# A change to a kernel

A Trainium2 kernel in Tile. Each change is traced through the code before it is run; then its result is given, and at the end why.

## The inputs

From the reference program:

~~~python
D_MODEL = 1024
BATCH = 1
SEQ = 1024
DEPTH = 1
CHUNK = 64
Q_BLOCK = 128
POOL_WINDOWS = (2, 4, 8, 16)
N_POOL_GROUPS = len(POOL_WINDOWS)
POOL_GROUP_DIM = D_MODEL // 8
POOL_DIM = N_POOL_GROUPS * POOL_GROUP_DIM
N_HEADS = 8
HEAD_DIM = D_MODEL // 16
V_HEAD_DIM = 2 * HEAD_DIM
QK_DIM = N_HEADS * 2 * HEAD_DIM
V_DIM = N_HEADS * V_HEAD_DIM
IN_DIM = POOL_DIM + 2 * QK_DIM + V_DIM
D_FF = 4 * D_MODEL
N_BRANCHES = 2
EPS = 1e-6
kernel_name = "hybrid_pool_diffattn_gated_encoder"
_drawn_inputs = setup_inputs
def setup_inputs(seed: int = 0) -> dict:
    key = jax.random.key(seed)
    ks = jax.random.split(key, 20)
    f32 = jnp.float32
    def nrm(k, shape, fan_in):
        return jax.random.normal(k, shape, f32) * (fan_in ** -0.5)
    def gain(k, shape):
        return 1.0 + 0.05 * jax.random.normal(k, shape, f32)
    return {
        "x": jax.random.normal(ks[0], (BATCH, SEQ, D_MODEL), f32),
        "g_mix": gain(ks[1], (DEPTH, D_MODEL)),
        "w_in": nrm(ks[2], (DEPTH, D_MODEL, IN_DIM), D_MODEL),
        "w_pool_grp": nrm(ks[3], (DEPTH, N_POOL_GROUPS, POOL_GROUP_DIM, POOL_GROUP_DIM), POOL_GROUP_DIM),
        "pool_scale": gain(ks[4], (DEPTH, POOL_DIM)),
        "g_q": gain(ks[5], (DEPTH, HEAD_DIM)),
        "g_k": gain(ks[6], (DEPTH, HEAD_DIM)),
        "lambda_qk": 0.1 * jax.random.normal(ks[7], (DEPTH, 4, HEAD_DIM), f32),
        "g_sub": gain(ks[8], (DEPTH, V_HEAD_DIM)),
        "w_branch_pool": nrm(ks[9], (DEPTH, POOL_DIM, D_MODEL), POOL_DIM),
        "w_branch_attn": nrm(ks[10], (DEPTH, V_DIM, D_MODEL), V_DIM),
        "w_gate": nrm(ks[11], (DEPTH, D_MODEL, N_BRANCHES * D_MODEL), D_MODEL),
        "b_gate": 0.01 * jax.random.normal(ks[12], (DEPTH, N_BRANCHES * D_MODEL), f32),
        "w_out": nrm(ks[13], (DEPTH, D_MODEL, D_MODEL), D_MODEL),
        "g_ffn": gain(ks[14], (DEPTH, D_MODEL)),
        "w_up": nrm(ks[15], (DEPTH, D_MODEL, D_FF), D_MODEL),
        "w_down": nrm(ks[16], (DEPTH, D_FF, D_MODEL), D_FF),
    }
def setup_inputs(seed=0):
    import zlib
    import numpy as np
    out = dict(_drawn_inputs(seed))
    spreads = {}
    factors = {'pool_scale': 2.671, 'g_q': 2.828, 'g_k': 2.782, 'g_sub': 2.739, 'b_gate': 8.0}
    for name, (base, spread) in spreads.items():
        noise = np.random.default_rng([zlib.crc32(name.encode()), seed]).standard_normal(out[name].shape)
        drawn = base * np.exp(spread * noise) if base else spread * noise
        out[name] = __import__('jax').numpy.asarray(drawn.astype(out[name].dtype))
    for name, factor in factors.items():
        out[name] = (out[name] * factor).astype(out[name].dtype)
    return out
~~~

## The kernel

This version passes the check below. Parts that the changes do not touch are left out, as marked.

~~~python
from contextlib import ExitStack, contextmanager, nullcontext
import concourse.bass as bass
import concourse.tile as tile
from concourse import mybir
from concourse.masks import make_identity
from concourse._compat import with_exitstack
F32 = mybir.dt.float32
F32R = mybir.dt.float32r
I32 = mybir.dt.int32
AF = mybir.ActivationFunctionType
ALU = mybir.AluOpType
AX = mybir.AxisListType
PSUM = bass.MemoryType.PSUM
DRAM = bass.MemoryType.DRAM
P = 128
S = 1024
D = 1024
NT = S // P
NK = D // P
# ... lines 20 to 23 left out
EPS = 1e-6
MASKED = 1.0e30
BIG = 3.0e38
LAMBDA_INIT = 0.2
N_U, N_W, N_RAW, N_V = 11, 8, 2, 6
N_FW, N_FR, N_FO = 4, 2, 2
N_Q, N_QN = 2, 3
N_Z, N_S, N_T, N_F = 2, 2, 2, 1
N_YU = 5
N_QKVW = 8 * H
NX = [-9, -9, -9, -9, 2, 2, 3, 3]
LX = [-2, -2, -2, -2, 0, 0, 1, 1]
FU = 170
N_W1, N_W2 = 9, 16
POOL_W = (3,)
# ... lines 39 to 51 stand in the diff
}
O_TAIL = "a0 70 n0 71 n1 72 n2 40 s0 n3 73 41 s1 42 t0 s2 43 t1 s3"
A_ROOM = {"1": 1, "2": 0, "6": 1, "5": 0, "3": 1, "7": 0, "4": 1}
N_OP, N_E1, N_E2, N_R1, N_R2 = 8, 11, 6, 4, 3
@with_exitstack
def encoder_kernel(
    ctx: ExitStack,
    tc: tile.TileContext,
    x: bass.AP,
    g_mix: bass.AP,
    w_in: bass.AP,
# ... lines 63 to 77 left out
):
    nc = tc.nc
    x, out = x[0], out[0]
    w_in, w_gate, w_out = w_in[0], w_gate[0], w_out[0]
# ... lines 82 to 84 left out
    dram = ctx.enter_context(tc.tile_pool(name="dram", bufs=1, space=DRAM))
    ops = ctx.enter_context(ExitStack())
    wpool = ops.enter_context(tc.tile_pool(name="wpool", bufs=1))
# ... lines 88 to 90 left out
    fwpool = mix.enter_context(tc.tile_pool(name="fwpool", bufs=N_FW))
# ... lines 92 to 94 left out
    fq = attn.enter_context(tc.tile_pool(name="fq", bufs=1))
    up = attn.enter_context(tc.tile_pool(name="up", bufs=N_U))
    ps_z = mix.enter_context(tc.tile_pool(name="ps_z", bufs=N_Z, space=PSUM))
    ps_f = mix.enter_context(tc.tile_pool(name="ps_f", bufs=N_F, space=PSUM))
    def pad(pool_, n):
        pool_.tile([P, n], F32, tag=f"pad{n}", name=f"pad{n}")
    pad(fq, 32)
    hcount = [0]
    def htile(shape, dt, name, th):
        if th == 0:
            hcount[0] += 1
        return (hp1 if th else hp0[(hcount[0] - 1) // 4 % 2]).tile(shape, dt, tag="H", name=name)
    def ut(shape, dt, name):
        return up.tile(shape, dt, tag="U", name=name)
    def raw(shape, name):
        return rpool.tile(shape, F32, tag="raw", name=name)
    def f(ap):
        return ap.bitcast(F32)
    def split(hi, lo, src, lo_eng=None):
        made = nc.scalar.copy(hi, src)
        (lo_eng or nc.vector).tensor_tensor(lo, src, f(hi), op=ALU.subtract)
        return made
    def mm3(ps, lhs_hi, lhs_lo, rhs_hi, rhs_lo, first, last, more=False):
        kw = {"skip_group_check": True} if more else {}
        nc.tensor.matmul(ps, lhs_hi, rhs_hi, start=first, stop=False, **kw)
        nc.tensor.matmul(ps, lhs_hi, rhs_lo, start=False, stop=False, **kw)
        return nc.tensor.matmul(ps, lhs_lo, rhs_hi, start=False, stop=last, **kw)
    wcount = [0]
    def wt(shape, name, dt=F32R):
        wcount[0] += 1
        if wcount[0] > N_QKVW and (wcount[0] - N_QKVW - 1) % (N_W + N_FW) >= N_W:
            return fw_tile(shape, name, dt)
        return w_tile(shape, name, (wcount[0] - 1 - (N_QKVW if wcount[0] > N_QKVW else 0)) % (N_W if wcount[0] <= N_QKVW else N_W + N_FW) // 4 % 2, dt)
    def w_tile(shape, name, i, dt=F32R):
        return wpool.tile(shape, dt, tag=f"W{int(i)}", name=name, bufs=N_W // 2)
    fwcount, fw_all = [0], [True]
    def fw_tile(shape, name, dt=F32R):
        n = fwcount[0]
        fwcount[0] += 1
        return fwpool.tile(shape, dt, tag="fT" if fw_all[0] and n // 2 % 2 else "fw", name=name, bufs=N_FW // 2)
    def fo_tile(name):
        return fp.tile([P, 528], F32, tag="fo", name=name, bufs=N_FO)
    def fr_tile(shape, name):
        return fp.tile(shape, F32, tag="fr", name=name, bufs=N_FR)
    def fu_tile(name):
        return fq.tile([P, S], F32, tag="fu", name=name)
    def load_cols(src, c0, name, nk=NK):
        rw = raw([P, nk, P], f"r{name}")
        nc.sync.dma_start(rw, src[0 : nk * P, c0 : c0 + P].rearrange("(kk p) c -> p kk c", p=P))
        ws = []
        for j in range(0, nk, 4):
            w = wt([P, 2, 4, P], f"w{name}_{j}")
            split(w[:, 0], w[:, 1], rw[:, j : j + 4, :], nc.gpsimd)
            ws.append(w)
        return ws
    def load_cols2(src, c0, name):
        rw = raw([P, 4, 2 * P], f"r{name}")
        nc.sync.dma_start(rw, src[0 : 4 * P, c0 : c0 + 2 * P].rearrange("(kk p) c -> p kk c", p=P))
        ws = []
        for j in range(2):
            w = wt([P, 2, 4, P], f"w{name}_{j}")
            split(w[:, 0], w[:, 1], rw[:, :, j * P : (j + 1) * P], nc.gpsimd)
            ws.append([w])
        return ws
    loads = {}
    def load_rows(src, r0, c0, name, tile_fn):
        rw = raw([P, 2, 512], f"r{name}")
        loads[name[:2]] = nc.sync.dma_start(rw, src[r0 : r0 + 2 * P, c0 : c0 + 512].rearrange("(kk p) c -> p kk c", p=P))
        ws = []
        for j in range(2):
            w = tile_fn([P, 2, 512], f"w{name}_{j}")
            split(w[:, 0], w[:, 1], rw[:, j, :], nc.gpsimd)
            ws.append(w)
        return ws
    def proj_T(ps, ws, rhs, th, nk=NK):
        for k in range(nk):
            w = ws[k // 4]
            r_hi, r_lo = rhs(k, th)
            mm3(ps, w[:, 0, k % 4, :], w[:, 1, k % 4, :], r_hi, r_lo, k == 0, k == nk - 1)
        return ps
    def load_split(src, r0, name, tile_fn, scale=None):
        rw = raw([P, S], f"r{name}") if scale is None else wt([P, S], f"r{name}", F32)
        nc.sync.dma_start(rw, src[r0 : r0 + P, :])
        if scale is not None:
            rbs, row = scale
            n = S // len(rbs)
            for i, rb in enumerate(rbs):
                js = slice(i * n, (i + 1) * n)
                nc.sync.dma_start(rb, row[js].partition_broadcast(P))
                nc.vector.scalar_tensor_tensor(rw[:, js], rw[:, js], gs, rb, op0=ALU.mult, op1=ALU.mult)
        ts = []
        for th in range(2):
            t = tile_fn([P, 2, 512], F32R, f"{name}_{th}", th)
            split(t[:, 0, :], t[:, 1, :], rw[:, th * 512 : (th + 1) * 512])
            ts.append(t)
        return ts
    def gate(gts, c):
        for gt, c0, c1 in gts:
            for th in range(c0 // 512, c1 // 512):
                nc.sync.dma_start(gt[:, th * 512 - c0 : th * 512 - c0 + 512], gd[c % NK][th if c < NK else 3 - th])
            nc.scalar.activation(gt, gt, AF.Sigmoid, bias=cols[:, c : c + 1], scale=1.0 if c < NK else -1.0)
    def whole(g):
        return [(g, 0, S)], [g[:, 0:512], g[:, 512:S]]
    def pair(t):
        return t[:, 0, :], t[:, 1, :]
    def branch_pool(d, ws, ps_fn):
        m = htile([P, S], F32, f"mp{d}", 1)
        for th in range(2):
            ps = proj_T(ps_fn(f"bp{d}_{th}"), ws, lambda k, th: pair(ypT[k][th]), th, nk=4)
            nc.scalar.copy(m[:, th * 512 : (th + 1) * 512], ps)
        mp.append(m)
# ... lines 206 to 218 left out
    g_cols = const.tile([P, NK], F32, name="g_cols")
    y_dram = dram.tile([D, S], F32, name="y_dram")
    r_dram = dram.tile([H, S], F32, name="r_dram")
    p_dram = dram.tile([POOLD, S], F32, name="p_dram")
    gd = [dram.tile([4, P, 512], F32, name=f"gd{c}") for c in range(NK)]
    gw_sum = {i: dram.tile([S // 2, D], F32, name=f"gw_sum{i}") for i in "1234"}
    h_dram = [[dram.tile([S // 2, 512], F32, name=f"h_dram{i}{j}") for j in range(2)] for i in range(2)]
    t2_dram = dram.tile([S // 2, 512], F32, name="t2_dram")
    yd = dram.tile([S, D], F32, name="yd")
    marks = {}
    def rsq(dst, ss, n, c):
        nc.vector.tensor_scalar(dst, ss, c, EPS, op0=ALU.mult, op1=ALU.add)
        marks["POOL"] = nc.gpsimd.tensor_tensor(dst, dst, mhalf[:, :n], op=ALU.pow).ins
    def norm_transpose(xt, gb, t, dst, hn, small, banks):
        th, c0 = t // 4, (t % 4) * P
# ... lines 234 to 237 left out
        for j in range(2):
            js = slice(j * 512, (j + 1) * 512)
            nc.vector.scalar_tensor_tensor(hn[:, js], xt[:, js], rs, gb[:, js], op0=ALU.mult, op1=ALU.mult)
            trp, trtag = banks[j % len(banks)]
            ps = trp.tile([P, 512], F32, tag=trtag, name=f"hps{t}_{j}")
            for i in range(4):
                k = 4 * j + i
                nc.tensor.transpose(ps[:, i * P : (i + 1) * P], hn[:, k * P : (k + 1) * P], identf)
            for i in range(2):
                kp = 2 * j + i
                src = ps[:, i * 256 : (i + 1) * 256].rearrange("p (a b) -> p a b", a=2)
                h_hi[t] = split(dst[kp, th, 0][:, :, c0 : c0 + P], dst[kp, th, 1][:, :, c0 : c0 + P], src)
    h_hi = {}
    def alloc_T(tile_fn, prefix, th):
        return {
            (kp, th, hl): tile_fn([P, 2, 512], F32R, f"{prefix}{kp}_{th}_{hl}", th)
# ... lines 254 to 270 stand in the diff
        pool, tag = (ps_f, "f") if nb[0] % 3 == 0 else (ps_z, "z")
        return pool.tile([P, 512], F32, tag=tag, name=name)
    def fill_bank(name):
        return ps_f.tile([P, 512], F32, tag="f", name=name)
    def fill_proj(ws, th, name, bank_fn=fill_bank):
        ps = bank_fn(name)
        for k in range(NK):
            w = ws[k // 4]
            mm3(
                ps, w[:, 0, k % 4, :], w[:, 1, k % 4, :],
# ... lines 281 to 293 stand in the diff
            nc.scalar.copy(u[:, th * 512 : (th + 1) * 512], ps)
            n0 = 16 * th
            src = u[:, 512 * th - n0 : 512 * (th + 1)]
            n = 512 + n0
            cur, sh = src, 1
            while sh < win:
                nxt = fo_tile(f"sum{g}_{th}_{sh}")
                nc.gpsimd.tensor_copy(nxt[:, 0:sh], cur[:, 0:sh])
                nc.vector.tensor_tensor(nxt[:, sh:n], cur[:, sh:n], cur[:, 0 : n - sh], op=ALU.add)
                cur = nxt
                sh *= 2
            e = 0
            if th == 0:
                e = win - 1
                nc.vector.tensor_tensor(cur[:, 0:e], cur[:, 0:e], inv[:, 0:e], op=ALU.mult)
                nc.vector.tensor_tensor(cur[:, 0:e], cur[:, 0:e], src[:, 0:e], op=ALU.subtract)
            e += n0
            nc.vector.scalar_tensor_tensor(
                cur[:, e:n], cur[:, e:n], 1.0 / win, src[:, e:n], op0=ALU.mult, op1=ALU.subtract
# ... lines 313 to 318 stand in the diff
            yp = fo_tile(f"yps{g}_{th}")
            nc.scalar.activation(yp[:, 0:512], ps, AF.Copy, scale=cols[:, 16 + g : 17 + g])
            nc.scalar.dma_start(p_dram[g * P : (g + 1) * P, th * 512 : (th + 1) * 512], yp[:, 0:512])
    def gate_sums(what):
        def wq(i, j):
            return w_gate[j * 512 : (j + 1) * 512, i * D : (i + 1) * D]
        n = int(what[1])
        if what[0] in "hi":
            kp, th = n // 2, n % 2
            dst = h_dram[kp // 2][th][kp % 2 * 256 : kp % 2 * 256 + 256, :].rearrange("(i p) c -> p i c", p=P)
            if what[0] == "i":
                with tc.issue_after(marks["POOL"]):
                    nc.gpsimd.dma_start(dst, f(hT[kp, th, 1]), accum_op=ALU.add)
# ... lines 332 to 373 stand in the diff
            "5": (gw_sum["1"], 0, c0), "6": (gw_sum["2"], 0, c0), "7": (gw_sum["3"], 0, c0),
# ... lines 375 to 430 stand in the diff
        ps_o = ph.enter_context(tc.tile_pool(name="ps_o", bufs=1, space=PSUM))
        ps_t = ph.enter_context(tc.tile_pool(name="ps_t", bufs=N_T, space=PSUM))
        def s1(shape, dt, name, tag, bufs=1):
            return sp.tile(shape, dt, tag=tag, name=name, bufs=bufs)
        xs = {}
        queued = {}
        in_turn = [True]
        @contextmanager
        def behind():
            with ExitStack() as stack:
                for ins in queued.values():
                    stack.enter_context(tc.issue_after(ins))
                yield
        def q(make, *args, **kw):
            if not in_turn[0]:
                return make(*args, **kw)
            with behind():
                done = make(*args, **kw)
            queued[done.ins.engine] = done.ins
            return done
        def utf(shape, name):
            return ut(shape, F32, name)
        def kv_tiles(h):
            K = [ut([P, 2, 512], F32R, f"K{h}_{i}") for i in range(2)]
            V = [ut([P, 4, 2, P], F32R, f"V{h}_{i}") for i in range(2)]
            KV[h] = (K, V)
        def load_x(t):
            xs[t] = htile([P, D], F32, f"x{t}", 1) if t < 2 else ut([P, D], F32, f"x{t}")
# ... lines 459 to 461 left out
        w_qkv = w_in[:, POOLD:].rearrange("(kk p) (s c) -> p kk s c", p=P, s=3)
        Wh = {}
        raws = {}
        def load_w(h, kp, raw_fn=raw):
            rw = raw_fn([P, 2, 384], f"rqkv{h}_{kp}")
            for i in range(2):
                q(
                    nc.sync.dma_start, rw[:, i, :].rearrange("p (s c) -> p s c", s=3),
                    w_qkv[:, 2 * kp + i, :, h * P : (h + 1) * P],
                )
            raws[h, kp] = rw
        def hn_tile(t):
            if t == 0:
                return htile([P, D], F32, "hn0", 1)
            return fu_tile(f"hn{t}") if FU >> t & 1 else ut([P, D], F32, f"hn{t}")
        def norm_x(t):
            if t % 4 == 0:
                hT.update(alloc_T(htile, "hT", t // 4))
            norm_transpose(xs.pop(t), gmb, t, hT, hn_tile(t), sp, [(ps_t, "tr"), (ps_s, "sc")])
        def split_w(h, kp, eng):
            rw = raws.pop((h, kp))
            for i in range(2):
                w = wt([P, 2, 384], f"wqkv{h}_{2 * kp + i}")
                split(w[:, 0, :], w[:, 1, :], rw[:, i, :], eng)
                Wh.setdefault(h, []).append(w)
        KV = {}
        hT = {}
# ... lines 489 to 496 left out
        def early(shape, name):
            return htile(shape, F32, name, 1)
        g_rows = early([NK, P], "g_rows")
# ... lines 500 to 513 left out
        hT.update(alloc_T(htile, "hT", 0))
        gmb = ut([P, D], F32, "gmb")
# ... lines 516 to 524 left out
        def scale(t):
            xt, hn, ss, s1_, rs = row[t]
            if t < 2:
                q(
                    dve.tensor_tensor_reduce, out=hn[:, 512:D], in0=xt[:, 512:D], in1=xt[:, 512:D],
                    scale=1.0, scalar=D * EPS, op0=ALU.mult, op1=ALU.add, accum_out=s1_,
# ... lines 531 to 533 left out
                q(dve.tensor_scalar, rs, s1_, ss, 1.0 / D, op0=ALU.add, op1=ALU.mult)
            else:
                q(dve.tensor_scalar, rs, ss, 1.0 / D, EPS, op0=ALU.mult, op1=ALU.add)
            if t == 0:
                q(dve.tensor_tensor, hn[:, 0:512], xt[:, 0:512], gmb[:, 0:512], op=ALU.mult)
            q(pol.tensor_tensor, rs, rs, mhalf[:, 0:1], op=ALU.pow)
        def scale_1():
            xt, hn, ss, s1_, rs = row[1]
            q(dve.tensor_scalar, rs, s1_, ss, 1.0 / D, op0=ALU.add, op1=ALU.mult)
            q(pol.tensor_tensor, rs, rs, mhalf[:, 0:1], op=ALU.pow)
        def turn(t, j):
            xt, hn, ss, s1_, rs = row[t]
            js = halves[j]
# ... lines 547 to 557 left out
        def split_h(t, kp, ps):
            src = ps[:, kp % 2 * 256 : (kp % 2 + 1) * 256].rearrange("p (a b) -> p a b", a=2)
            hi, lo = (hT[kp, 0, hl][:, :, t * P : (t + 1) * P] for hl in range(2))
            h_hi[t] = q(act.copy, hi, src)
            q(dve.tensor_tensor, lo, src, f(hi), op=ALU.subtract)
        def split_k(k, hi=True):
# ... lines 564 to 585 left out
        h0 = [turn(0, j) for j in range(2)]
# ... lines 587 to 599 left out
        h1 = [turn(1, 0)]
# ... lines 601 to 612 left out
        h2 = [turn(2, j) for j in range(2)]
# ... lines 614 to 618 left out
        rows = sp.tile([32, P], F32, name="rows")
# ... lines 620 to 641 left out
        def small_params():
            nc.vector.tensor_tensor(lp, lqk[:, 0:4:2, :], lqk[:, 1:4:2, :], op=ALU.mult)
            nc.vector.tensor_reduce(ls, lp, axis=AX.X, op=ALU.add)
            nc.scalar.activation(ls, ls, AF.Exp)
            nc.vector.scalar_tensor_tensor(
                nlam, ls[:, 1:2], -LAMBDA_INIT, ls[:, 0:1], op0=ALU.add, op1=ALU.subtract
# ... lines 648 to 650 left out
        nlam = sp.tile([P, 1], F32, name="nlam")
# ... lines 652 to 658 left out
        def head_start(h):
            kv_tiles(h)
            Zs[h] = sp.tile([P, 2, NT], F32, tag="Z", name=f"Z{h}", bufs=2)
# ... lines 662 to 665 left out
        def stage_qkv(h, t):
            th, c0 = t // 4, (t % 4) * P
            z = ps_z.tile([P, 512], F32, tag="z", name=f"z{h}_{t}")
            st[h, t] = {"z": z}
            for k in range(NK):
                l_hi = hT[k // 2, th, 0][:, k % 2, c0 : c0 + P]
                l_lo = hT[k // 2, th, 1][:, k % 2, c0 : c0 + P]
                w = Wh[h][k]
                mm3(z[:, 0:384], l_hi, l_lo, w[:, 0, :], w[:, 1, :], k == 0, k == NK - 1)
                yield
        def stage_prep(h, t):
# ... lines 677 to 680 left out
            nc.scalar.activation(
                sq[:, :, 0:HD], z[:, 0:256].rearrange("p (a b) -> p a b", a=4), AF.Square, scale=HD ** -0.5
            )
            nc.vector.tensor_reduce(ms, sq, axis=AX.X, op=ALU.add)
            marks["POOL"] = nc.gpsimd.tensor_tensor(ms, ms, mhalf[:, 0:4], op=ALU.pow).ins
            split(V[th][:, t % 4, 0, :], V[th][:, t % 4, 1, :], z[:, 256:384])
            qn = s1([P, 4, HD], F32, f"qn{h}_{t}", "qn", N_QN)
            nc.vector.tensor_tensor(
# ... lines 689 to 691 left out
                op=ALU.mult,
            )
            st[h, t] = {"qn": qn}
            yield
        def stage_qkT(h, t):
            th, c0 = t // 4, (t % 4) * P
            if t == 0:
                nc.gpsimd.tensor_scalar(gghs[h], gcol, -(2.0 ** (h + 1)), None, op0=ALU.mult)
# ... lines 700 to 710 left out
            c1 = c0 + 2 * P
            for m in range(2):
                own, other = halves[m], halves[1 - m]
                q, k = tr[own, 0 : 2 * P], tr[own, 2 * P : 4 * P]
                k_hi, q_hi = K[own, m, c0:c1], Q[own, m, 0, :]
                g = gghs[h][own]
                nc.scalar.activation(k_hi, k, AF.Copy, scale=g)
                nc.vector.scalar_tensor_tensor(K[other, m, c0:c1], k, g, f(k_hi), op0=ALU.mult, op1=ALU.subtract)
                nc.scalar.copy(q_hi, q)
                nc.vector.tensor_tensor(Q[other, m, 0, :], q, f(q_hi), op=ALU.subtract)
                nc.vector.tensor_tensor(Q[own, m, 1, :], q, f(q_hi), op=ALU.subtract)
                nc.scalar.copy(Q[other, m, 1, :], q)
            for j in range(2):
                st[h, t + j]["Q"] = Q[:, :, :, j * P : (j + 1) * P]
            yield
        def stage_scores(h, t):
            K, Q = KV[h][0], st[h, t]["Q"]
            n = (t + 1) * P
            if t < 4:
                sb = ut([P, 2, 512], F32, f"s{h}_{t}")
                s = [sb[:, 0, :], sb[:, 1, :]]
            else:
                s = [ut([P, S], F32, f"s{h}_{t}_{i}") for i in range(2)]
            nm = sp.tile([P, 2, 2], F32, tag="nm", name=f"nm{h}_{t}", bufs=3)
            Z = Zs[h]
            o0 = S - P - P * t
            for i in range(2):
                last = None
                for c in range(0, n, 512):
# ... lines 740 to 742 left out
                    dst = sc[:, 0:w]
                    if w == P:
                        rhs = rhs.unsqueeze(1).broadcast_to([P, 2, P])
                        dst = sc[:, 0 : 2 * P].rearrange("p (a b) -> p a b", a=2)
                    nc.tensor.matmul(dst, Q[:, i, 0, :], rhs, start=True, stop=False)
                    nc.tensor.matmul(dst, Q[:, i, 1, :], rhs, start=False, stop=True)
                    acc = nm[:, i, c // 512 : c // 512 + 1]
                    nc.vector.tensor_tensor_reduce(
                        out=s[i][:, c : c + w], in0=sc[:, 0:w], in1=dist[:, o0 + c : o0 + c + w],
                        scale=2.0 ** -(h + 1), scalar=BIG if last is None else last,
                        op0=ALU.add, op1=ALU.min, accum_out=acc,
                    )
# ... lines 755 to 768 stand in the diff
            if (h, t) == (H - 1, NT - 1):
                nc.vector.tensor_scalar(zero, Z[:, 1, t : t + 1], 0.0, None, op0=ALU.mult)
            st[h, t]["a"] = s[0]
            yield
        def new_AT(h, p):
            views, groups = {}, []
            for j in range(0, 2 * p + 2, 4):
                if 2 * p + 2 - j >= 4:
                    hi = ut([P, 4, 256], F32R, f"AT{h}_{p}_{j}h")
                    lo = ut([P, 4, 256], F32R, f"AT{h}_{p}_{j}l")
                else:
                    b = ut([P, 2, 2, 256], F32R, f"AT{h}_{p}_{j}")
                    hi, lo = b[:, 0], b[:, 1]
                groups.append((hi, lo))
                for i in range(min(4, 2 * p + 2 - j)):
                    views[j + i] = (hi[:, i, :], lo[:, i, :])
            for v in views[2 * p + 1]:
                nc.gpsimd.memset(f(v[:, 0:P]), 0.0)
            ATs[h, p] = (views, groups)
        def stage_aT(h, t):
# ... lines 789 to 791 left out
            groups = ATs[h, p][1]
            a = st[h, t]["a"]
            for j in range((t + 4) // 4):
# ... lines 795 to 801 left out
                hi, lo = groups[j]
                split(hi[:, 0:nb, qc : qc + P], lo[:, 0:nb, qc : qc + P], src)
                if j == (t + 4) // 4 - 1:
                    del st[h, t]
                yield
        def stage_pv(h, p):
            V, views = KV[h][1], ATs.pop((h, p))[0]
            po = ps_o.tile([P, 512], F32, tag="o", name=f"po{h}_{p}")
            nkt = 2 * p + 2
            for kt in range(nkt):
                v = V[kt // 4]
                mm3(
# ... lines 814 to 816 left out
                if kt % 2 and kt < nkt - 1:
                    yield
# ... lines 819 to 821 left out
            nc.scalar.copy(oS, po[:, 0:256])
# ... lines 823 to 826 left out
            split(oqs[:, 0, :], oqs[:, 1, :], oq)
            st[h, p, "o"] = (po, oq, oqs)
            yield
        def stage_ssq(h, p):
            po, oq, oqs = st.pop((h, p, "o"))
            nc.tensor.matmul(po[:, 256:512], ones, oqs[:, 0, :], start=True, stop=False)
            nc.tensor.matmul(po[:, 256:512], ones, oqs[:, 1, :], start=False, stop=True)
            for i in range(2):
                nc.vector.tensor_tensor_reduce(
                    out=oq[:, i * P : (i + 1) * P], in0=po[:, 256 + i * P : 256 + (i + 1) * P], in1=identf,
                    scale=1.0, scalar=0.0, op0=ALU.mult, op1=ALU.add,
                    accum_out=SS[h][:, 2 * p + i : 2 * p + i + 1],
                )
            yield
        def stage_norm(h):
# ... lines 842 to 844 left out
            nc.vector.tensor_tensor(r, SS[h], rz, op=ALU.mult)
            nc.vector.tensor_tensor(r, r, rz, op=ALU.mult)
            nc.vector.tensor_scalar(r, r, 1.0 / P, EPS, op0=ALU.mult, op1=ALU.add)
            nc.gpsimd.tensor_tensor(r, r, mhalf, op=ALU.pow)
            nc.gpsimd.tensor_tensor(r, r, rz, op=ALU.mult)
            tr = ps_t.tile([P, 512], F32, tag="tr", name=f"trr{h}")
            nc.tensor.transpose(tr[0:NT, 0:P], r, identf)
            rT = sp.tile([NT, P], F32, tag="rT", name=f"rT{h}")
            nc.scalar.copy(rT, tr[0:NT, 0:P])
            nc.scalar.dma_start(r_dram[h].rearrange("(t q) -> t q", q=P), rT)
            yield
# ... lines 856 to 859 left out
        def stage(w, g):
            h, t = divmod(g, NT)
            if w == "A":
                if t == 0:
                    head_start(h)
                yield from stage_qkv(h, t)
            elif w == "B":
                yield from stage_prep(h, t)
            elif w == "C" and t % 2:
                yield from stage_qkT(h, t - 1)
            elif w == "D":
                yield from stage_scores(h, t)
            elif w == "E":
                yield from stage_aT(h, t)
            elif w == "F" and t % 2:
                yield from stage_pv(h, t // 2)
            elif w == "H" and t % 2:
                yield from stage_ssq(h, t // 2)
            elif w == "R" and t == NT - 1:
                yield from stage_norm(h)
            elif w == "W" and t == 0 and h:
# ... lines 881 to 886 stand in the diff
                if LX[t] == g:
                    load_x(t)
            for t in range(1, NT):
                if NX[t] == g:
                    with tc.issue_after(h_hi[t - 2].ins) if t < 6 else nullcontext():
                        norm_x(t)
            if g == G_DIST:
                with behind():
                    distances()
            if g == G_COLS:
# ... lines 897 to 902 stand in the diff
                    i = g - tok[1]
                    gens[tok] = stage(tok[0], i) if 0 <= i < N else iter(())
                next(gens[tok], None)
            for gen in gens.values():
                for _ in gen:
                    pass
            while made < F_UNITS and made < (g - F_FROM) * F_PACE:
                made += next(units)
# ... lines 911 to 916 stand in the diff
        eng.tensor_tensor(out_, a, b, op=ALU.subtract)
    dve, pool = nc.vector, nc.gpsimd
    vpool = attn.enter_context(tc.tile_pool(name="vpool", bufs=N_V))
    pb = mix.enter_context(tc.tile_pool(name="pb", bufs=5, space=PSUM))
    nbank = [0]
    def vt(shape, dt, name):
        return vpool.tile(shape, dt, tag="V", name=name)
    def bank(name):
        nbank[0] += 1
        i = nbank[0] % 8
        if 1 <= i <= 3:
            return (ps_f if i == 3 else ps_z).tile([P, 512], F32, tag="f" if i == 3 else "z", name=name)
        return pb.tile([P, 512], F32, tag="b", name=name)
    def ypt_tile(shape, dt, name, th):
        return htile(shape, dt, name, 0)
    def yt_tile(d):
        fn = ut if d < N_YU else vt
        return lambda shape, dt, name, th: fn(shape, dt, name)
    def tmp(name):
        nbank[1] += 1
        return fr_tile([P, 512], name) if nbank[1] % 4 in (1, 2) else fo_tile(name)[:, 0:512]
    nbank.append(0)
# ... lines 939 to 941 left out
    w_sum = [dram.tile([S // 2, D], F32, name=f"w_sum{i}") for i in range(2)]
    def w_out_sums(d):
        b1, b2 = (vt([P, D], F32, f"wos{d}_{i}") for i in range(2))
        for i, b in enumerate((b1, b2)):
            nc.sync.dma_start(b, w_out[(d + 4 * i) * P : (d + 4 * i + 1) * P, :])
        (b11, b12), (b21, b22) = ((b[:, 0:512], b[:, 512:D]) for b in (b1, b2))
# ... lines 948 to 951 left out
        for i, b in enumerate((b1, b2)):
            nc.sync.dma_start(w_sum[i][d * P : (d + 1) * P, :], b)
    for d in range(NK):
        if d % 2 == 0 and d + 2 < NK:
            ws_bp[d + 2] = load_cols2(w_branch_pool, (d + 2) * P, f"bp{d + 2}")
        elif d > NK - 4:
# ... lines 958 to 962 left out
        if d % 4 < 2:
            rb = [fu_tile(f"rb{d}") if d % 2 else ut([P, S], F32, f"rb{d}")]
        else:
            rb = [tmp(f"rb{d}_{i}") for i in range(2)]
        yT.append(load_split(y_dram, d * P, f"yT{d}", yt_tile(d), (rb, r_dram[d])))
    def half(d, th):
        return mp[d][:, th * 512 : (th + 1) * 512]
    def a_set(j, d):
        t = hp0[A_ROOM[j]].tile([P, 2, 512], F32R, tag="H", name=f"A{j}_{d}")
        a_sets.setdefault(j, []).append(t)
        split(t[:, 0, :], t[:, 1, :], half(*A_RAW[j](d)))
    a_sets = {}
    for d in range(NK):
        if d + 2 < NK:
            ws_ba[d + 2] = load_cols(w_branch_attn, (d + 2) * P, f"ba{d + 2}")
        ws = ws_ba.pop(d)
        gp = [tmp(f"gp{d}_{th}") for th in range(2)]
        gate([(gp[0], 0, 512), (gp[1], 512, S)], d)
        for th in range(2):
            nc.vector.tensor_tensor(half(d, th), half(d, th), gp[th], op=ALU.mult)
        ga = fu_tile(f"ga{d}") if d % 2 else ut([P, S], F32, f"ga{d}")
        gate(whole(ga)[0], NK + d)
        for th in range(2):
            hs = slice(th * 512, (th + 1) * 512)
            ps = proj_T(bank(f"ba{d}_{th}"), ws, lambda k, th: pair(yT[k][th]), th)
            mg = tmp(f"mg{d}_{th}")
            nc.vector.tensor_tensor(mg, ps, ga[:, hs], op=ALU.mult)
            add(pool, half(d, th), mg, half(d, th))
            if th == 0:
                a_set("1" if d < 4 else "2", d % 4)
        if d >= 4:
            e = d - 4
            add(dve, half(e, 1), half(e, 1), half(d, 1))
# ... lines 996 to 998 left out
    def pool_of(stack, name, bufs, space=None, side=None):
        kw = {} if space is None else {"space": space}
        return stack.enter_context(
            tc.tile_pool(name=name, bufs=bufs, reuse_waits="tile", side=side, **kw)
# ... lines 1003 to 1007 left out
    pr1 = pool_of(hs, "pr1", N_R1, side="right")
    pr2 = [pool_of(hs, "pr20", 1, side="right")]
    nt = pool_of(norms, "nt", 1, side="right")
    py = [pool_of(norms, f"py{i}", 1, side="right") for i in range(4)]
    Bq = {
        q: tuple(nb_pool.tile([P, 4, 512], F32R, tag="h", name=f"B{q}{i}") for i in "hl")
# ... lines 1014 to 1022 left out
    def w_set(j):
        src, d0, dh = W_SRC[j]
        room = fw_tile if j in "67" else lambda shape, name: w_tile(shape, name, j not in "23")
        ws = []
# ... lines 1027 to 1029 left out
    def o_product(ps, j, t, ws):
        c0 = t * P
# ... lines 1032 to 1041 left out
    def b_split(q, c0, src, eng):
        hi, lo = Bq[q]
# ... lines 1044 to 1048 left out
        nc.scalar.activation(sq, src, AF.Square, accum_out=squares[t][:, j : j + 1])
    def norm_scale(t, src):
# ... lines 1051 to 1055 left out
        for j in range(2):
            js = slice(j * 512, (j + 1) * 512)
# ... lines 1058 to 1063 left out
        ps = [bank_fn(j, f"hb{t}_{j}") for j in range(2)]
# ... lines 1065 to 1094 left out
    ws = {j: w_set(j) for j in "12"}
# ... lines 1096 to 1105 left out
        ps = pb.tile([P, 512], F32, tag="b", name=f"oY{t}")
# ... lines 1107 to 1138 left out
    for step in O_TAIL.split():
# ... lines 1140 to 1167 left out
    by = pool_of(mlp_ps, "by", 1, PSUM)
    bm = pool_of(mlp_ps, "bm", 1, PSUM)
    bx = pool_of(mlp_ps, "bx", 1, PSUM)
    def ev(name, shape=(P, 512)):
        return e1.tile(list(shape), F32, tag="ev", name=name)
# ... lines 1173 to 1175 left out
    def second_half(t, after=None):
        c0 = (t - 4) * P
# ... lines 1178 to 1182 left out
        cs = slice(c0, c0 + P)
# ... lines 1184 to 1187 left out
    def combine(q):
        for t in range(4, NT):
            c0 = (t - 4) * P
# ... lines 1191 to 1202 left out
    NP = w_up.shape[1] // 256
# ... lines 1204 to 1207 left out
    SIDES = {
# ... lines 1209 to 1213 left out
    def u_product(ps, j, a):
        hi, lo = Bq[SIDES[j][1]]
# ... lines 1216 to 1227 left out
    def up_pair(p):
        cols_p = w_up[:, p * 2 * P : (p + 1) * 2 * P].rearrange("(kk p) (i c) -> i p kk c", p=P, i=2)
        def load(i, pool_):
            r = pool_.tile([P, NK, P], F32, tag="rw", name=f"wu{p}_{i}")
# ... lines 1232 to 1236 left out
        A = load(0, pr1)
# ... lines 1238 to 1249 left out
        def store(name, src, queue=nc.sync):
# ... lines 1251 to 1268 left out
        Z = zp.tile([P, 512], F32, tag=zt, name=f"Z{p}", bufs=zb)
# ... lines 1270 to 1297 left out
    pairs = [up_pair(p) for p in range(NP)]
# ... lines 1299 to 1303 left out
        for _ in range(2 - p):
# ... lines 1305 to 1325 left out
    for _ in pairs[0]:
# ... lines 1327 to 1335 left out
        for _ in pairs[p]:
# ... lines 1337 to 1352 left out
    def kept(tag, q):
# ... lines 1354 to 1356 left out
    def quarter(j, q, ab, dh):
        nraw[1] += j not in "1t"
        first = q % 4 < 2 if j == "1" else j != "t" and nraw[1] % 3 == 0
        r = prws[0 if first else 1].tile([P, 2, 512], F32, tag="rw", name=f"wd{j}_{q}_{ab}{dh}")
# ... lines 1361 to 1389 left out
    def operands(j, q):
# ... lines 1391 to 1394 left out
        for n, src, pool_ in (("u", ur, puo), ("w", second(j, q), pwo)):
            hi, lo = (pool_.tile([P, 2, 512], F32R, tag="op", name=f"{n}{j}_{q}{x}") for x in "hl")
# ... lines 1397 to 1466 left out
def kernel(**inputs):
# ... lines 1468 to 1474 left out
    for name in _INS:
        a = _np.ascontiguousarray(inputs[name])
        arrays[f"in_{name}_dram"] = a
        args.append(nc.dram_tensor(f"in_{name}_dram", a.shape, _mybir.dt.from_np(a.dtype), kind="ExternalInput").ap())
    for i, (shape, dtype) in enumerate(_OUTS):
        dt = _mybir.dt.from_np(_np.dtype(dtype))
        args.append(nc.dram_tensor(f"out_{i}_dram", shape, dt, kind="ExternalOutput").ap())
# ... lines 1482 to 1486 left out
~~~

## The check

Each version is built for the chip and then run in the instruction-level simulator with its race detector on. The run must end, and the outputs must be finite and agree with the reference within bounds. A version can fail by a data race, a semaphore race, a deadlock, NaN or inf, wrong values, a read of memory that it has not written, or a refusal by the build. The simulator fills memory that was never written with NaN and refuses most reads of bytes that still belong to an earlier tile. Tile gives a tile its slot at its first write; tiles of one tag take their slots in the order in which the code first writes them, while other ready work may be reordered; a deadlock over slots is found when the kernel is built.

## Change 1, to the kernel above

~~~diff
--- before.py
+++ after.py
@@ -39,13 +39,15 @@
 G_DIST, G_COLS = 3, 2
 O = "B1 C2 H7 D4 R8 E5 F6 W-2 A0"
 ORDER = [(w[0], int(w[1:])) for w in O.split()]
-F_FROM, F_PACE, F_UNITS = 4, 1.03, 62
-G_PLAN = "A A A U A U A U A U A A . tB B B B B B B B B . t6 6 6 6 6 6 6 6 6 . t4 4 4 4 4 4 4 4 4 . t7 7 7 7 7 7 7 7 7"
+F_FROM, F_PACE, F_UNITS = 4, 0.72, 42
+G_PLAN = "A U A U A U A U A A A A B B B B B B B B"
 G_SUMS = {
-    9: "h0", 10: "i0 c1", 11: "h1", 12: "i1 a10", 13: "a11", 14: "h2", 15: "i2 c2", 16: "h3", 17: "i3 c3", 18: "a20",
-    19: "a21", 20: "h4", 21: "i4 a30", 22: "a31", 23: "h5", 24: "i5 c4", 25: "h6", 26: "i6 a40", 27: "a41", 28: "h7", 29: "i7",
+    9: "h0 h1", 10: "i0 c10", 11: "i1 c11", 12: "h2 a10", 13: "i2 a11",
+    17: "h3 c20 c30", 18: "i3 c21 c31", 19: "h4 a20", 20: "i4 a21", 21: "h5 a30",
+    25: "i5 a31 c40", 26: "h6 c41", 27: "i6 a40", 28: "h7 a41", 29: "i7",
 }
-G_TO = {"1": (1, 4), "2": (0, 1), "6": (1, 4), "7": (2, 4), "5": (2, 3), "3": (1, 2), "4": (3, 4)}
+G_TO = {"1": (1, 4), "2": (0, 1), "5": (2, 3), "3": (1, 2)}
+T1_FROM, T_FROM = 41, 61
 A_RAW = {
     "1": lambda d: (d, 0), "2": lambda d: (d + 4, 0), "6": lambda d: (d, 0), "5": lambda d: (d, 1),
     "3": lambda d: (d + 4, 0), "7": lambda d: (d, 1), "4": lambda d: (d + 4, 1),
@@ -254,17 +256,6 @@
             for kp in range(NK // 2)
             for hl in range(2)
         }
-    def fill_w(src, c0, name):
-        ws = []
-        for j in range(2):
-            rw = fr_tile([P, 4, P], f"fr{name}_{j}")
-            nc.sync.dma_start(
-                rw, src[j * 512 : (j + 1) * 512, c0 : c0 + P].rearrange("(kk p) c -> p kk c", p=P)
-            )
-            w = fw_tile([P, 2, 4, P], f"fw{name}_{j}")
-            split(w[:, 0], w[:, 1], rw, nc.gpsimd)
-            ws.append(w)
-        return ws
     nb = [0]
     def spare_bank(name):
         nb[0] += 1
@@ -281,13 +272,10 @@
                 hT[k // 2, th, 0][:, k % 2, :], hT[k // 2, th, 1][:, k % 2, :], k == 0, k == NK - 1,
             )
         return ps
-    def pool_group(g):
+    def pool_group(g, ws):
         win = WINDOWS[g]
-        ws = fill_w(w_in, g * P, f"pool{g}")
         rg = fr_tile([P, P], f"rgrp{g}")
         nc.sync.dma_start(rg, w_pool_grp[g])
-        wg = fq.tile([P, 2, P], F32R, tag="wg", name=f"wgrp{g}")
-        split(wg[:, 0, :], wg[:, 1, :], rg, nc.gpsimd)
         u = fu_tile(f"u{g}")
         for th in range(2):
             ps = fill_proj(ws, th, f"u{g}_{th}")
@@ -313,6 +301,10 @@
             )
             m = fq.tile([P, 2, 512], F32R, tag="mx", name=f"mix{g}_{th}")
             split(m[:, 0, :], m[:, 1, :], cur[:, n0:n])
+            if th == 0:
+                wg = fq.tile([P, 2, P], F32R, tag="wg", name=f"wgrp{g}")
+                with held("ACT"):
+                    split(wg[:, 0, :], wg[:, 1, :], rg, nc.gpsimd)
             yield
             ps = ps_f.tile([P, 512], F32, tag="f", name=f"yp{g}_{th}")
             mm3(ps, wg[:, 0, :], wg[:, 1, :], m[:, 0, :], m[:, 1, :], True, True)
@@ -332,42 +324,74 @@
             else:
                 with tc.issue_after(marks["SP"]):
                     nc.sync.dma_start(dst, f(hT[kp, th, 0]))
-        elif what[0] == "c":
-            src = (None, wq(1, 0), gw_sum["1"], wq(1, 0), gw_sum["2"])[n]
-            with tc.issue_after(marks["SP"]):
-                nc.sync.dma_start(gw_sum[what[1]], src)
         else:
-            src = (None, wq(1, 1), wq(0, 0), wq(0, 0), wq(0, 1))[n]
+            pairs = {"c": (wq(1, 0), gw_sum["1"], wq(1, 0), gw_sum["2"]), "a": (wq(1, 1), wq(0, 0), wq(0, 0), wq(0, 1))}
             r = slice(int(what[2]) * 256, int(what[2]) * 256 + 256)
-            with tc.issue_after(marks["POOL"]):
-                nc.gpsimd.dma_start(gw_sum[what[1]][r, :], src[r, :], accum_op=ALU.add, max_dma_last_dim=1024)
+            dst, src = gw_sum[what[1]][r, :], pairs[what[0]][n - 1][r, :]
+            with tc.issue_after(marks["SP" if what[0] == "c" else "POOL"]):
+                if what[0] == "c":
+                    nc.sync.dma_start(dst, src)
+                else:
+                    nc.gpsimd.dma_start(dst, src, accum_op=ALU.add, max_dma_last_dim=1024)
     T = {}
-    def t_set(j):
+    def held(mark):
+        return tc.issue_after(marks[mark])
+    def t1_set():
+        rws = {}
+        for step in range(6):
+            k = step - 1
+            if 0 <= k < 4:
+                if k < 2:
+                    t = fq.tile([P, 2, 512], F32R, tag=("fu", "mx")[k], name=f"T5_{k}")
+                else:
+                    t = fwpool.tile([P, 2, 512], F32R, tag="fT", name=f"T5_{k}", bufs=N_FW // 2)
+                T["5", k] = t
+                rw = rws.pop(k)
+                a, b = rw[:, 0:512], rw[:, 512:S]
+                with held("DVE"):
+                    nc.vector.tensor_tensor(a, a, b, op=ALU.subtract)
+                nc.sync.dma_start(t2_dram[k * P : (k + 1) * P, :], a)
+                split(t[:, 0, :], t[:, 1, :], a)
+            if step < 4:
+                rw = rws[step] = raw([P, S], f"rT5_{step}")
+                for i in range(2):
+                    nc.sync.dma_start(rw[:, i * 512 : (i + 1) * 512], h_dram[0][i][step * P : (step + 1) * P, :])
+            if step == 5:
+                with held("POOL"):
+                    nc.gpsimd.dma_start(t2_dram, h_dram[1][1], accum_op=ALU.add, max_dma_last_dim=1024)
+            yield
+    def t_sets():
+        rws = []
         for k in range(4):
-            if k < 2:
-                t = fq.tile([P, 2, 512], F32R, tag=("fu", "mx")[k], name=f"T{j}_{k}")
-            else:
-                t = fwpool.tile([P, 2, 512], F32R, tag="fT", name=f"T{j}_{k}", bufs=N_FW // 2)
-            T[j, k] = t
             rows = slice(k * P, (k + 1) * P)
-            rw = raw([P, S], f"rT{j}_{k}")
-            a, b = rw[:, 0:512], rw[:, 512:S]
-            if j == "6":
-                nc.sync.dma_start(a, t2_dram[rows, :])
-            else:
-                sa, sb = {
-                    "5": (h_dram[0][0], h_dram[0][1]), "7": (h_dram[1][1], h_dram[0][1]), "4": (t2_dram, h_dram[1][0]),
-                }[j]
-                nc.sync.dma_start(a, sa[rows, :])
-                nc.sync.dma_start(b, sb[rows, :])
-                nc.vector.tensor_tensor(a, a, b, op=ALU.subtract)
-            if j == "5":
-                nc.sync.dma_start(t2_dram[rows, :], a)
-            split(t[:, 0, :], t[:, 1, :], a)
-        if j == "5":
-            nc.gpsimd.dma_start(t2_dram, h_dram[1][1], accum_op=ALU.add, max_dma_last_dim=1024)
+            for srcs in ((t2_dram, h_dram[1][0]), (h_dram[1][1], h_dram[0][1])):
+                rw = htile([P, S], F32, f"rT{k}", 0)
+                for i in range(2):
+                    nc.sync.dma_start(rw[:, i * 512 : (i + 1) * 512], srcs[i][rows, :])
+                rws.append(rw)
+        for _ in range(3):
+            yield
+        for j in "674":
+            for k in range(4):
+                if j == "7":
+                    t = w_tile([P, 2, 512], f"T{j}_{k}", 1)
+                else:
+                    t = htile([P, 2, 512], F32R, f"T{j}_{k}", 1)
+                T[j, k] = t
+                hi, lo = t[:, 0, :], t[:, 1, :]
+                rw = rws[2 * k + (j == "7")]
+                a, b = rw[:, 0:512], rw[:, 512:S]
+                with held("DVE"):
+                    if j == "6":
+                        with held("ACT"):
+                            nc.scalar.activation(hi, a, AF.Copy, scale=-1.0)
+                        nc.vector.scalar_tensor_tensor(lo, a, -1.0, f(hi), op0=ALU.mult, op1=ALU.subtract)
+                    else:
+                        nc.vector.tensor_tensor(b, a, b, op=ALU.subtract)
+                        split(hi, lo, b)
+            yield
     g_unit, in_tail = [0], [False]
-    def gate_weights(j, c):
+    def gate_raw(j, c, make):
         c0 = c * P
         src, r0, c0 = {
             "1": (w_gate, 0, c0), "2": (w_gate, 512, c0), "4": (w_gate, 512, D + c0), "3": (gw_sum["4"], 0, c0),
@@ -375,56 +399,103 @@
         }[j]
         n = g_unit[0]
         g_unit[0] += 1
-        rw = fr_tile([P, 4, P], f"frg{j}_{c}")
+        rw = make([P, 4, P], f"frg{j}_{c}")
         with ExitStack() as later:
-            if n < 6:
+            if n < 4:
                 later.enter_context(tc.issue_after(h_hi[n // 2 + 2].ins))
                 later.enter_context(tc.issue_after(loads["x3"].ins))
             marks["SP"] = nc.sync.dma_start(rw, src[r0 : r0 + 512, c0 : c0 + P].rearrange("(kk p) c -> p kk c", p=P)).ins
-            w = fw_tile([P, 2, 4, P], f"fwg{j}_{c}")
-            split(w[:, 0], w[:, 1], rw, nc.gpsimd)
-        return w
-    def gate_unit(js, c):
-        ws = [gate_weights(j, c) for j in js]
-        ps = (spare_bank if in_tail[0] else fill_bank)(f"g{js}_{c}")
-        for n, (j, w) in enumerate(zip(js, ws)):
-            for k in range(4):
-                if j in "123":
-                    b = [hT[k // 2 + 2 * (j != "1"), int(j == "3"), hl][:, k % 2, :] for hl in range(2)]
-                else:
-                    b = pair(T[j, k])
-                mm3(ps, w[:, 0, k, :], w[:, 1, k, :], *b, k == 0 and n == 0, k == 3, n > 0)
+        return rw
+    def gate_matmuls(ps, j, w, first):
+        for k in range(4):
+            if j in "123":
+                b = [hT[k // 2 + 2 * (j != "1"), int(j == "3"), hl][:, k % 2, :] for hl in range(2)]
+            else:
+                b = pair(T[j, k])
+            mm3(ps, w[:, 0, k, :], w[:, 1, k, :], *b, k == 0 and first, k == 3, not first)
+    def load_unit(w, c):
+        if w == "U":
+            rws = []
+            for j in range(2):
+                rw = fr_tile([P, 4, P], f"frpool{c}_{j}")
+                marks["SP"] = nc.sync.dma_start(
+                    rw, w_in[j * 512 : (j + 1) * 512, c * P : (c + 1) * P].rearrange("(kk p) c -> p kk c", p=P)
+                ).ins
+                rws.append(rw)
+            return rws
+        return [gate_raw(j, c, fr_tile) for j in {"A": "12", "B": "53"}[w]]
+    def split_unit(w, c, rws):
+        ws = []
+        for i, rw in enumerate(rws):
+            wt_ = fw_tile([P, 2, 4, P], f"fw{w}{c}_{i}")
+            with held("ACT") if "ACT" in marks else nullcontext():
+                split(wt_[:, 0], wt_[:, 1], rw, nc.gpsimd)
+            ws.append(wt_)
+        return ws
+    def gate_unit(w, c, ws):
+        ps = (spare_bank if in_tail[0] else fill_bank)(f"g{w}_{c}")
+        for n, (j, wj) in enumerate(zip({"A": "12", "B": "53"}[w], ws)):
+            gate_matmuls(ps, j, wj, n == 0)
             fo = fo_tile(f"go{j}_{c}")
-            if j == "6":
-                nc.scalar.activation(fo[:, 0:512], ps, AF.Copy, scale=-1.0)
-            else:
-                nc.scalar.copy(fo[:, 0:512], ps)
+            nc.scalar.copy(fo[:, 0:512], ps)
             q0, q1 = G_TO[j]
             dst = gd[c][q0:q1].rearrange("q p t -> p q t")
             from_ = fo[:, 0:512].unsqueeze(1).broadcast_to([P, q1 - q0, 512])
-            if j in "12":
+            if w == "A":
                 nc.scalar.dma_start(dst, from_)
             else:
                 nc.gpsimd.dma_start(dst, from_, accum_op=ALU.add)
     def fillers():
-        turn, groups = {}, 0
+        units, turn = [], {}
         for w in G_PLAN.split():
-            if w[0] == "t":
-                fw_all[0] = False
-                t_set(w[1].replace("B", "5"))
-            elif w == ".":
-                yield 1
-            elif w == "U":
-                for _ in pool_group(groups):
+            units.append((w, turn.setdefault(w, 0)))
+            turn[w] += 1
+        nxt = load_unit(*units[0])
+        for i, (w, c) in enumerate(units):
+            fw_all[0] = i < units.index(("B", 0)) - 2
+            ws = split_unit(w, c, nxt)
+            def ahead():
+                return load_unit(*units[i + 1]) if i + 1 < len(units) else None
+            if w == "U":
+                gen = pool_group(c, ws)
+                next(gen)
+                yield 2
+                nxt = ahead()
+                for _ in gen:
                     yield 2
-                groups += 1
             else:
-                js = {"A": "12", "B": "53"}.get(w, w)
-                gate_unit(js, turn.setdefault(w, 0))
-                turn[w] += 1
-                yield len(js)
-        fw_all[0] = True
-        fwcount[0] = 0
+                nxt = ahead()
+                gate_unit(w, c, ws)
+                yield 2
+    def last_gates():
+        nw = [0]
+        def raw_tile(shape, name):
+            if nw[0] % 4 < 2:
+                return fr_tile(shape, name)
+            return fo_tile(name)[:, 0:512].rearrange("p (a b) -> p a b", a=4)
+        def weights(j, c):
+            rw = gate_raw(j, c, raw_tile)
+            nw[0] += 1
+            w = (w_tile if nw[0] % 6 < 4 else lambda s, n, i: fwpool.tile(s, F32R, tag="fw", name=n, bufs=N_FW // 2))(
+                [P, 2, 4, P], f"w{j}_{c}", 0
+            )
+            split(w[:, 0], w[:, 1], rw, nc.gpsimd)
+            return w
+        for c0 in range(0, NK, 2):
+            cs = (c0, c0 + 1)
+            ps = {c: spare_bank(f"gX_{c}") for c in cs}
+            kept = {}
+            for c in cs:
+                b2, b1 = ut([P, 2, 512], F32, f"gk{c}"), ut([P, 512], F32, f"gl{c}")
+                nc.sync.dma_start(b2, gd[c][1:3].rearrange("q p t -> p q t"))
+                nc.sync.dma_start(b1, gd[c][3])
+                kept[c] = {"6": b2[:, 0, :], "7": b2[:, 1, :], "4": b1}
+            for j in "674":
+                for c in cs:
+                    gate_matmuls(ps[c], j, weights(j, c), j == "6")
+                    k = kept[c][j]
+                    nc.vector.tensor_tensor(k, ps[c], k, op=ALU.add)
+                    nc.scalar.dma_start(gd[c]["674".index(j) + 1], k)
     with ExitStack() as ph:
         sp = ph.enter_context(tc.tile_pool(name="sp", bufs=1))
         ps_s = ph.enter_context(tc.tile_pool(name="ps_s", bufs=N_S, space=PSUM))
@@ -755,14 +826,16 @@
                     last = acc
                     if c + 512 < n:
                         yield
-                nc.scalar.activation(
+                marks["ACT"] = nc.scalar.activation(
                     s[i][:, 0:n], s[i][:, 0:n], AF.Exp, bias=last, scale=-1.0, accum_out=Z[:, i, t : t + 1]
-                )
+                ).ins
                 if i == 0:
                     yield
             cf = sp.tile([P, 1], F32, tag="cf", name=f"cf{h}_{t}", bufs=3)
             nc.vector.reciprocal(cf, Z[:, 1, t : t + 1])
-            nc.vector.scalar_tensor_tensor(cf, cf, Z[:, 0, t : t + 1], nlam, op0=ALU.mult, op1=ALU.mult)
+            marks["DVE"] = nc.vector.scalar_tensor_tensor(
+                cf, cf, Z[:, 0, t : t + 1], nlam, op0=ALU.mult, op1=ALU.mult
+            ).ins
             nc.vector.scalar_tensor_tensor(
                 s[0][:, 0:n], s[1][:, 0:n], cf, s[0][:, 0:n], op0=ALU.mult, op1=ALU.add
             )
@@ -881,6 +954,7 @@
                 for kp in range(NK // 2):
                     load_w(h, kp)
                     split_w(h, kp, nc.gpsimd)
+        t1_prep, t_prep = t1_set(), t_sets()
         units, made = fillers(), 0
         for g in range(-2, N + 10):
             for t in range(4, NT):
@@ -897,6 +971,10 @@
                 columns()
             for what in G_SUMS.get(g, "").split():
                 gate_sums(what)
+            if g >= T1_FROM:
+                next(t1_prep, None)
+            if g >= T_FROM:
+                next(t_prep, None)
             gens = {}
             for tok in ORDER:
                 if tok not in gens:
@@ -911,6 +989,9 @@
         in_tail[0] = True
         for _ in units:
             pass
+        for _ in t_prep:
+            pass
+        last_gates()
     def add(eng, out_, a, b):
         eng.tensor_tensor(out_, a, b, op=ALU.add)
     def sub(eng, out_, a, b):
~~~

### Trace

1. Hunks, in order.
   - Constants: `G_PLAN` becomes 4 U, 8 A, 8 B; `F_UNITS` 42, `F_PACE` 0.72; `G_SUMS` is re-timed; `G_TO` loses 6, 7 and 4.
   - `fill_w` is removed; `pool_group` takes `ws`, and splits `wg` later (fq tag `wg`).
   - `gate_sums` halves the `c` copies.
   - `t1_set` (tags `fu`, `mx`, `fT`, `raw`) and `t_sets` (tag `H` in hp0 and hp1, tag `W1`) replace `t_set`.
   - `gate_raw`, `load_unit`, `split_unit` and `gate_unit` prefetch through tags `fr`, `fw`, `fT`, `fo`.
   - `fillers` is rewritten, and its closing lines `fw_all[0] = True` and `fwcount[0] = 0` are gone.
   - `last_gates` uses tags `U`, `fr`, `fo`, `W0`, `fw` and banks `z`, `f`.
   - `marks["ACT"]` and `marks["DVE"]` are set in `stage_scores`; the main loop steps the preparation generators and drains them.

2. Are the marks set before use? Fillers start when `made < (g - 4) * 0.72`, so at g=5. Stage D has offset 4 and first runs at g=4, setting ACT and DVE. The first U is built at g=7. `split_unit` also tests `"ACT" in marks`. The first SP mark comes from `gate_raw` at g=5, ahead of the sums at g=9. Nothing is missing.

3. Do the sums read written rows? c10 and c11 run at 10 and 11, a10 and a11 at 12 and 13, c20 and c21 (copying `gw_sum["1"]`) at 17 and 18, a20 and a21 at 19 and 20, c40 and c41 at 25 and 26, a40 and a41 at 27 and 28. The pairs index n-1 gives the old sources. c30 and c31 precede a30 (21) and a31 (25). Each h precedes its i. These are DRAM tiles, so Tile tracks the dependencies; order holds.

4. Unit timing. A yields 2, U yields 2 twice, B yields 2: 16+16+16 = 48. The four Us end at made=24, near g=35; unit 9 is split at g=41; the first B is reached at g=49; 42 is reached at g=60, leaving three Bs for the tail.
   T5: step 0 loads at g=41, T5_0 takes `fu` at 42 and T5_1 takes `mx` at 43, after the last U. T5_2 and T5_3 take `fT` at 44 and 45. Unit 9 has n=18, 19, so n//2=9 is odd and it uses `fT` at g=41, before them. Units 10 and later have `fw_all` False (`i < 12 - 2`) and use `fw`. The first B finds T5 complete.

5. Does T4 wait on itself through `H` in hp1? At g=64 T6 needs four slots and hT kp 0,1 of th=1 are finished after stage A at g=63. At g=66 T4 may need the slots of hT kp 2,3, which the three tail Bs (`j == "3"`) still read. Those Bs use `fr`, `fw`, `fo` and PSUM, never T4, and ready work may pass the waiting write. No cycle. The eight `rws` raise `hcount` from 8 to 16, so hp0 parity for ypT is unchanged, and hT th=0 is last read at g=59.

6. Arithmetic. T6 is written negated, `scale=-1.0` and `-1.0*a - hi`. T7 = h11-h01 and T4 = t2-h10 match the old sources (`rws[2k+1]`, `rws[2k]`). The cumulative bank gives -P6, -P6+P7, -P6+P7+P4 for rows 1, 2, 3, equal to the old ranges (1,4), (2,4), (3,4). `kept` rows match `"674".index(j) + 1`. Values agree.

7. Banks in `last_gates`. Each c has its own bank; `k == 0 and first` starts once for j=6, later groups accumulate. The Trainium skill's PSUM page says a matmul without `first_mm` adds where the bit is set, and the mid-group read is allowed when synchronised; Tile orders the DVE add against the next matmul. DVE takes one PSUM and one SBUF input. The pairs use z,z / f,z / z,f / z,z after the three tail banks; both live ones fit. W0 has 4 slots and `fw` 2, consumed one weight at a time.

8. What went with the removed end of `fillers`? The old code ended with `fw_all[0] = True`. In the new loop `fw_all[0] = i < units.index(("B", 0)) - 2` is evaluated last at i=19 and gives 19 < 10, False. No printed line sets it again. Thereafter `tag="fT" if fw_all[0] and n // 2 % 2 else "fw"` always yields `fw`, with `bufs=N_FW // 2` = 2. Before, four consecutive tiles took fw, fw, fT, fT: four slots. Later users now have two.

9. Who needs four? Question one: `wt`, at positions 8 to 11 of its twelve-tile rotation. `load_split` with a scale frees its tile after the split; a `ba` set of two frees after its own `proj_T`. A following set in the same tag waits for the earlier product, which does not read it. Exact positions depend on left-out lines; this looks like lost overlap only.

10. Question two: `room = fw_tile if j in "67"` in `w_set`. A set covers 512 rows; `load_rows` yields two [P,2,512] tiles per 256 rows, and the W alternative has `N_W // 2` = 4 slots per tag, so a set is four tiles (the filling loop is left out, but the counts agree). With two slots, tiles 2 and 3 can be written only after tiles 0 and 1 are released, which requires every product of that set. `O_TAIL` runs `70 n0 71 n1 72 ... 73`: four products with the same `ws`.

11. Can reordering escape? Product 70 cannot finish without tiles 2 and 3. They wait for the tile 0 and 1 matmuls of 71, 72 and 73. Those could run early only if their PSUM banks were available ahead of `n0` and its neighbours. Banks are handed out in code order within a tag, `pb` has 5, and the norm steps sit between the products and want banks for `hb{t}_{j}`. If n0 consumes the outcome of 70 and its banks come before that of 71, the chain is 70 → tile 2 → release of tile 0 → 71 → bank after n0 → 70. Set 6 has the same shape. The bodies of `o_product` and of the tail steps are left out, so that bank link is not provable from print; the four-tile set in two slots is.

12. Weighing. The gate rewrite itself traces clean: values, marks, DRAM order and banks agree. The lost reset halves the room for a set kept whole across four products, and a slot cycle would be found when the kernel is built, ahead of any simulated fault. The expectation is a deadlock at build; the escape is that all four products start early on separate banks.

Verdict before the run: it deadlocks (chance of passing: 22 in 100).

### Result

The version deadlocked.

~~~text
DeadlockException: Deadlock detected!
Tile wu3_1_10822 (needed by I-10823, InstDMACopy from kernel.py::1316) is waiting for a slot of tag 'rw' of pool 'pr20' (bufs=1); all of that tag's slots are held by wu0_1_10360.
Tile wo7_2_0_9795 (needed by I-9796, InstTensorCopy from kernel.py::116) is waiting for a slot of tag 'fw' of pool 'fwpool' (bufs=2); all of that tag's slots are held by wo7_0_0_9787, wo7_0_1_9790.
Tile AS2_0_10596 (needed by I-10597, InstTensorCopy from kernel.py::116) is waiting for a slot of tag 'W1' of pool 'wpool' (bufs=4); all of that tag's slots are held by wo4_0_0_9815, wo4_0_1_9818, wo4_2_0_9823, wo4_2_1_9826.
Tile A11_2_10476 (needed by I-10477, InstTensorCopy from kernel.py::116) is waiting for a slot of tag 'W0' of pool 'wpool' (bufs=4); all of that tag's slots are held by A11_0_10324, A11_1_10391, A12_0_10341, A12_1_10408.
Tile hb2_0_10021 (needed by I-10023, InstMatmult from kernel.py::1149) is waiting for a slot of tag 'z' of pool 'ps_z' (bufs=2); all of that tag's slots are held by hb0_0_9947, hb0_1_9948.
Tile hb3_0_10062 (needed by I-10064, InstMatmult from kernel.py::1149) is waiting for a slot of tag 'f' of pool 'ps_f' (bufs=1); all of that tag's slots are held by hb1_0_9984.
Tile oZ3_10081 (needed by I-10082, InstMatmult from kernel.py::121) is waiting for a slot of tag 'b' of pool 'pb' (bufs=5); all of that tag's slots are held by hb1_1_9985, hb3_1_10063, oZ0_9929, oZ1_9966, oZ2_10003.
Tile wu5_0_11094 (needed by I-11095, InstDMACopy from kernel.py::1316) is waiting for a slot of tag 'rw' of pool 'pr1' (bufs=4); all of that tag's slots are held by wu1_0_10387, wu2_0_10472, wu3_0_10520, wu4_0_10938.
If the tiles on a line above must be live at the same time, raise bufs= for their tag or give some of them another tag.
  line 1563, in kernel: with _tile.TileContext(nc, schedule_with_timeline_sim=True) as tc:
~~~

## Trying a fix

Steps 8, 10 and 11 found it: `wo7_2_0` needs tag `fw` (bufs=2), held by `wo7_0_0` and `wo7_0_1`, while `oZ3` waits in `b`. The repair must restore `fw_all[0] = True` and `fwcount[0] = 0` once the fillers end, so that each four-tile set again spans `fw` and `fT`.

~~~diff
--- before.py
+++ after.py
@@ -468,4 +468,6 @@
                 gate_unit(w, c, ws)
                 yield 2
+        fw_all[0] = True
+        fwcount[0] = 0
     def last_gates():
         nw = [0]
~~~

The fillers run out before `last_gates`, so later `fw_tile` calls alternate fw, fw, fT, fT from zero and set 7 finds four slots. `last_gates` names its `fw` tag itself and is untouched; T5_2 and T5_3 leave `fT` after the last B. The other lines of the message look like followers of this wait. The remaining risk is a second slot cycle or a fault in simulation that the build failure hid. Chance of passing: 80 in 100.

The patched version passed the check.

The patched version passed, though it was not run on a chip. That bears out the lost reset, and the check met no second fault behind it. The patch cures the fault, adds no order and gives up nothing of the change but the removal of those two lines.

The try's "must restore" is too wide: by the printed lines only `fw_all[0] = True` is needed, though that line alone was not run. Twenty units of two tiles leave `fwcount[0]` at 40, the same phase as 0. No other printed place needs mending.

## Why change 1 failed

The rule that decides it comes from the builder's message: tiles that must be live at the same time need a slot each. Before the change the closing line `fw_all[0] = True` protected `w_set`: its four tiles were spread over two tags of `N_FW // 2` slots. Why the `hb` banks in `pb` stay held rests on left-out lines.

On a chip. The build stops while the instructions are being ordered, so no program exists and nothing reaches a chip.

The trace in hindsight. The forecast of a deadlock at build was right. Steps 8 and 10 decided it.

Step 11 is false in "release of tile 0 → 71 → bank after n0 → 70": `oZ1` and `oZ2` already hold `pb` slots, and the bank missing is that of `oZ3`. That step rested on left-out lines, as it said.

Its "Set 6 has the same shape" is not borne out: no `wo6` tile is in the message. The products of that set are left out, so this stays open.

The doubt over reordering is settled: three products, likely 70, 71 and 72, took their banks early, and the fourth could not.

To carry over. When a rewritten generator drops closing lines that reset a shared flag or counter, trace every later user of that flag. Compare the slots it then gets with the tiles one set must keep live across all its products.
